# A change to a kernel

A Trainium2 kernel in raw Bass. Each change is traced through the code before it is run; then its result is given, and at the end why.

## The inputs

From the reference program:

~~~python
D_MODEL = 1024
BATCH = 1
SEQ = 256
DEPTH = 2
DA_HEADS = 4
DA_HEAD_DIM = 64
DA_QK_WIDTH = DA_HEADS * 2 * DA_HEAD_DIM
DA_WIDTH = DA_HEADS * 2 * DA_HEAD_DIM
MLA_HEADS = 8
MLA_Q_RANK = 256
MLA_KV_RANK = 128
MLA_NOPE = 64
MLA_ROPE = 32
MLA_V = 64
MLA_QK = MLA_NOPE + MLA_ROPE
MLA_WIDTH = MLA_HEADS * MLA_V
SSM_D_INNER = D_MODEL
SSM_HEAD_DIM = 64
SSM_HEADS = SSM_D_INNER // SSM_HEAD_DIM
SSM_GROUPS = 4
SSM_STATE = 128
SSM_CONV = 4
SSM_CHUNK = 128
SSM_CONV_DIM = SSM_D_INNER + 2 * SSM_GROUPS * SSM_STATE
FFN_DIM = 2816
FFN_CONV = 3
REL_BUCKETS = 32
REL_MAX_DIST = 128
ROPE_THETA = 10000.0
Q_BLOCK = 128
EPS = 1e-6
_IN_SIZES = (DA_QK_WIDTH, DA_QK_WIDTH, DA_WIDTH, MLA_Q_RANK, MLA_KV_RANK, MLA_ROPE,
             SSM_D_INNER, SSM_CONV_DIM, SSM_HEADS, 3 * D_MODEL)
IN_COLS = sum(_IN_SIZES)
_IN_OFFSETS = tuple(int(v) for v in np.cumsum(_IN_SIZES)[:-1])
f32 = jnp.float32
MEM_LEN = 256
HEAD_DIM = 64
N_CONV_GROUPS = 6
CONV_WIDTH = 31
N_Q_HEADS = 6
def setup_inputs(seed=0):
    out = dict(first_inputs(seed))
    for name, value in second_inputs(seed + 1).items():
        if name != "x":
            out[name + "_2"] = value
    return out
def setup_inputs(seed=0):
    import zlib
    import numpy as np
    out = dict(_drawn_inputs(seed))
    spreads = {}
    factors = {'norm_mix': 3.55,
     'norm_ffn': 2.746,
     'da_q_norm': 8.0,
     'da_k_norm': 8.0,
     'da_subln': 7.075,
     'mla_q_a_norm': 8.0,
     'mla_kv_a_norm': 8.0,
     'mla_q_norm': 8.0,
     'mla_k_norm': 8.0,
     'ssm_conv_b': 4.984,
     'ssm_d': 3.295,
     'ssm_norm': 5.755,
     'ffn_conv_b': 3.103,
     'ffn1_norm_2': 5.519,
     'mix_norm_2': 4.972,
     'conv_b_2': 3.063,
     'conv_ln_g_2': 5.706,
     'conv_ln_b_2': 6.28,
     'swa_q_norm_2': 8.0,
     'swa_k_norm_2': 8.0,
     'swa_sinks_2': 36.6,
     'mem_norm_2': 8.0,
     'mem_q_norm_2': 8.0,
     'mem_k_norm_2': 8.0,
     'ffn2_norm_2': 6.052}
    for name, (base, spread) in spreads.items():
        noise = np.random.default_rng([zlib.crc32(name.encode()), seed]).standard_normal(out[name].shape)
        drawn = base * np.exp(spread * noise) if base else spread * noise
        out[name] = __import__('jax').numpy.asarray(drawn.astype(out[name].dtype))
    for name, factor in factors.items():
        out[name] = (out[name] * factor).astype(out[name].dtype)
    return out
~~~

## The kernel

This version passes the check below. Parts that the changes do not touch are left out, as marked.

~~~python
from contextlib import ExitStack
import numpy as np
import concourse.bass as bass
from concourse import mybir
F32 = mybir.dt.float32
I32 = mybir.dt.int32
F32R = mybir.dt.float32r
ALU = mybir.AluOpType
ACT = mybir.ActivationFunctionType
AX = mybir.AxisListType.X
P = 128
T = 256
NC = T // P
D = 1024
KD = D // P
LAYERS = 2
FF = 2816
NJ = FF // P
EPS = 1e-6
NEG = -1e30
RING = 3
TURN = RING if RING % 2 == 0 else 2 * RING
UNIT = KD * P
SLOT = 3 * UNIT
TPS = 24
def proj(kind, *js):
    return [("proj", kind, j) for j in js]
def attention(units, at):
    steps = [("scores", "", 0), ("scores", "", 1)]
    for u in range(units + 2):
        if u < units:
            steps += [("soft", "", u)]
        if 1 <= u <= units:
            steps += [("prob", "", u - 1)]
        if u < len(at):
            steps += at[u]
        if 1 <= u <= units:
            steps += [("turn", "", u - 1)]
        if u + 2 < units:
            steps += [("scores", "", u + 2)]
        if u >= 2:
            steps += [("values", "", u - 2)]
    return steps
def spread(projs, norms, ropes=(), delay=3):
    after = [[] for _ in projs]
    last = {key: projs.index(("proj", *of)) for key, of in norms}
    for key, _ in norms:
# ... lines 48 to 61 left out
XBC_EARLY = 2
FILL_AT = (1, 1, 2, 1, 1, 1, 1, 2, 1, 1, 2, 1, 1, 1, 1, 3, 0, 0)
# ... lines 64 to 66 left out
       + proj("uk", 2 * n, 2 * n + 1) + (proj("va", 2 + n) if n < 2 else proj("uv", 2 * n - 4, 2 * n - 3))
       + Z[2 * n + 1]]
AT1 = deal(proj("xbc", *range(XBC_EARLY, 16)) + proj("gate", *range(8)), FILL_AT)
for u, n in ((7, 0), (11, 1)):
    AT1[u] = [("sq", "sub", n)] + AT1[u]
# ... lines 72 to 77 stand in the diff
                   [(("cq", 0), ("cq", 1)), (("ckv", 0), ("ckv", 0))]
                   + [(("q", n), ("qk", 2 * n + 1)) for n in range(2)]
                   + [(("k", n), ("qk", 2 * n + 5)) for n in range(2)]
# ... lines 81 to 99 stand in the diff
        rest, mixed, n = made[BIAS_EARLY:], [], 0
        for s in out:
            mixed.append(s)
            if s[0] in ("proj", "ada"):
                n += 1
                if n > 6 and n % 2 == 0 and rest:
                    mixed.append(rest.pop(0))
        assert not rest
        out = ada("m0", *range(KD)) + [("trig", "", 0)] + now + [("adat", "m0", 0), ("start", "", 0)] + mixed
# ... lines 109 to 115 stand in the diff
def sigmoids(*pairs):
    return [("sigm", "", n) for n in pairs]
def branch_a(*js):
    return [("branch", "brA", j) for j in js]
# ... lines 120 to 134 left out
AHEAD = 2
def split_units(steps):
    units = []
# ... lines 138 to 146 left out
    after = {early[u]: [] for u in early}
    for u in range(len(units)):
        at = early[u] if u < AHEAD else ("proj" if units[u - AHEAD][-1][0] == "gate" else "branch", *units[u - AHEAD][-1])
        after[at] = after.get(at, []) + [("wsplit", "", u)]
    for at, step in [(("cb", "", 3), ("ysplit", "", 0)), (("y", "", 2), ("xsplit", "", 0)), (("y", "", 4), ("xsplit", "", 1)),
                     (("y", "", 6), ("xsplit", "", 2)), (("branch", "brB", 3), ("xsplit", "", 3))] \
            + [(("branch", "brC", min(k + 1, KD - 1)), ("msplit", "", k)) for k in range(KD)]:
        after[at] = after.get(at, []) + [step]
# ... lines 155 to 170 left out
    [("vt", "mv", 0), ("vt", "mv", 1)] + taps(1, 2),
# ... lines 172 to 176 left out
STEPS2 = (proj("ca", 2) + proj("cg", 2) + [("glu", "", 2)] + proj("cg", 0) + proj("ca", 0) + proj("cg", 1) + taps(2, 0)
          + [("glu", "", 0)] + proj("k", 0) + proj("q", 2) + [("sq", "qb", 0)] + proj("q", 0) + taps(0, 0) + norm2("qb")
          + proj("q", 1) + [("sq", "qa", 0), ("mem", "sum", 0), ("rope", "", 1)] + taps(0, 1) + norm2("qa")
          + proj("v", 0) + proj("qm", 0) + [("rope", "", 0), ("vt", "v", 0), ("vt", "v", 1)]
          + attention(10, IN_ATTENTION)
          + out_part("oa", 6, 7) + [("ln", "", 2)] + out_part("ob", *range(8)) + out_part("oc", *range(8)))
OUT_K = {"oa": (3, 4, 5), "ob": (6, 7), "oc": (0, 1, 2)}
MIX2 = [(kind, j, len(OUT_K[kind]) if step == "out" else 8) for step, kind, j in STEPS2 if step in ("proj", "out")]
def ranges(blocks, first_tile):
    at, t = {}, first_tile
    for kind, j, n in blocks:
# ... lines 188 to 196 stand in the diff
        before = t1
    return marks
def head_of(u):
    return None if u < 8 and u % 2 == 0 else u // 2 if u < 8 else u - 4
def numbered(steps, *wanted):
    return {s: i for i, s in enumerate(s for s in steps if s[0] in wanted)}
class Plan1:
    def __init__(self, layer):
        self.a = steps1a(layer)
        self.units = split_units(STEPS1B)
        self.b = with_splits(STEPS1B, self.units)
        order = self.a + self.b
        self.mix = [(kind, j, j if step == "pad" else WIDTH.get(kind, 8)) for step, kind, j in order
# ... lines 210 to 221 stand in the diff
TILES2, END2 = ranges(MIX2, NJ * TPS)
MIX2_SLOTS = -(-(END2 - NJ * TPS) // TPS)
SLOTS2 = NJ + MIX2_SLOTS + NJ
USED2 = used_marks(MIX2, TILES2, NJ * TPS, (NJ + MIX2_SLOTS) * TPS)
USED2 = {key: (t1 - NJ * TPS, n) for key, (t1, n) in USED2.items()}
BASE1 = [sum(PLANS[i].slots + NJ for i in range(l)) for l in range(LAYERS + 1)]
BASE2 = [BASE1[LAYERS] + l * SLOTS2 for l in range(LAYERS + 1)]
def columns(*fields):
    at, n = {}, 0
    for name, width in fields:
        at[name] = n
# ... lines 233 to 249 left out
def build(nc, A, out):
    ctx = ExitStack()
    with ctx:
        def sb(name, shape, dt=F32):
            return ctx.enter_context(nc.sbuf_tensor(name, shape, dt))
        bank = [ctx.enter_context(nc.psum_tensor(f"bank{i}", [P, 512], F32)) for i in range(8)]
        with nc.sbuf_tensor("ring", [P, RING, SLOT], F32) as ring:
# ... lines 257 to 263 left out
        ones = sb("ones", [P, P])
# ... lines 265 to 272 left out
        cact = sb1("cact", [P, KD, 32])
        mods, acols = sb1("mods", [P, LAYERS, 48]), sb1("acols", [P, LAYERS, 16])
        work = {}
        def open_work(low_views=()):
# ... lines 277 to 279 left out
            with nc.sbuf_tensor(f"work{phases['n']}", [P, SPACE], F32) as work["W"]:
# ... lines 281 to 289 left out
        used = {"at": 0}
        def cut(n, shape=None):
            a = used["at"]
            used["at"] += n
            assert used["at"] <= SPACE, used["at"]
            v = work["W"][:, a:a + n]
            if shape is None:
                return v
            if len(shape) == 2:
                return v.rearrange("p (a b) -> p a b", a=shape[0])
            return v.rearrange("p (a b c) -> p a b c", a=shape[0], b=shape[1])
        sems = {}
        scope, chain, scope_name = [ctx], {}, {"n": 0, "now": ""}
        def S(name):
            if name not in sems:
                sems[name] = scope[-1].enter_context(nc.semaphore(name + scope_name["now"]))
            return sems[name]
        full = [S(f"slot_full{i}") for i in range(RING)]
# ... lines 308 to 331 left out
        class Engine:
            def __init__(self, eng, name):
                self.e, self.sem, self.name = eng, S(name + "_chain"), name
            def link(self, ins):
                chain[self.name] = chain.get(self.name, 0) + 1
                ins.then_inc(self.sem, 1)
                self.e.wait_ge(self.sem, chain[self.name])
        sum_bank = bank[6]
        def next_squares(act, tag, done):
            for j in range(KD):
                if done is not None:
# ... lines 343 to 345 left out
        def next_sum(pe, tag, j):
            pe.wait_ge(S(tag + "_next_squares"), j + 1)
            pe.matmul(sum_bank[:, 0:T], ones[:, :], h[:, j, :], start=j == 0,
                      stop=j == KD - 1).then_inc(S(tag + "_next_sum"), 1)
        def fetch(sp, g):
# ... lines 351 to 363 stand in the diff
                    sp.wait_ge(also, value + (g - first) * step)
                fetch(sp, g)
        def tile(t, base):
            return ring[:, (base + t // TPS) % RING, t % TPS * P:t % TPS * P + P]
        def pieces(tiles, base):
            out, t = [], tiles[0]
            while t < tiles[1]:
                end = min(tiles[1], (t // TPS + 1) * TPS)
                out.append((base + t // TPS, t % TPS * P, (end - t) * P, (t - tiles[0]) * P))
                t = end
            return out
        def need(pe, seen, base, t0, t1):
            for g in range(base + t0 // TPS, base + (t1 - 1) // TPS + 1):
                if g not in seen:
                    seen.add(g)
                    pe.wait_ge(full[g % RING], 16 * (g // RING + 1))
# ... lines 380 to 398 left out
        def norm_dve(dve, v, tag, ps, src, weight, dst, last, hbuf=h, rs=rs_x):
            dve.wait_ge(S(tag + "_rs"), 1)
            refine(dve, v, ps[:, 0:T], rs[:, :], hbuf[:, KD - 1, :], D, S(tag + "_read"), 1)
            for j in range(KD):
                dve.scalar_tensor_tensor(dst[:, j, :], src[:, j, :], weight(j), rs[:, :], ALU.mult,
                                         ALU.mult).then_inc(S(tag + last), 1)
# ... lines 405 to 409 left out
        def ffn_pe(pe, tag, conv, final):
            def narrow_pass(j, half, w_, part, start, stop, waits=()):
                for k in range(KD):
                    for name in waits:
                        pe.wait_ge(S(tag + name), k + 1)
                    c0 = half * UNIT + k * P
# ... lines 416 to 418 left out
            def wide_high(j, half, waits=()):
                for k in range(KD):
                    for name in waits:
                        pe.wait_ge(S(tag + name), k + 1)
                    c0 = half * UNIT + k * P
                    pe.matmul(up_out(j, half, False), w_hi[:, j % 2, c0:c0 + P], hh[:, k, :, :], start=k == 0,
                              stop=False)
            def wide_low(j, half):
                for k in range(KD):
                    c0 = half * UNIT + k * P
# ... lines 429 to 463 left out
            def down(j, n, first=False, last=False):
                pe.wait_ge(S(tag + "_down_lo"), n)
                pe.wait_ge(S(tag + "_g_lo"), n)
                for m_ in range(KD):
                    for p_, (w_, g_) in enumerate(((w_hi, g_hi), (w_hi, g_lo), (w_lo, g_hi))):
                        c0 = 2 * UNIT + m_ * P
                        mm = pe.matmul(acc[m_ // 2][:, m_ % 2 * T:m_ % 2 * T + T], w_[:, j % 2, c0:c0 + P],
                                       g_[:, j % 2, :],
                                       start=first and m_ % 2 == 0 and p_ == 0, stop=last and p_ == 2,
                                       skip_group_check=True)
# ... lines 474 to 493 left out
        def ffn_act(act, a, tag, base, conv):
            def one(j, n, w, peel=False, full_n=None):
                first = 2 if peel else 0
# ... lines 497 to 526 left out
            rounds = (NJ - 3) // TURN
# ... lines 528 to 542 left out
        def ffn_dve(dve, tag, base, conv):
            def one(j, n, w, peel=False, more=True):
# ... lines 545 to 547 left out
                if conv:
                    dve.wait_ge(S(tag + "_part"), n * 2)
                    for half in range(2):
                        dst, src = cv[:, j % 2, half, :], up_out(j, half, conv)
# ... lines 552 to 554 left out
                    for half in range(2):
                        dst, src = cv[:, j % 2, half, :], up_out(j, half, conv)
# ... lines 557 to 559 left out
                else:
                    for half in range(2):
                        dve.wait_ge(S(tag + "_part"), n * 2 + (half - 1))
                        dst = cv[:, j % 2, half, :]
                        dve.tensor_tensor(dst, up_out(j, half, conv)[:, 0:T], dst,
                                          ALU.add).then_inc(S(tag + ("_whole" if half else "_sum_a")), 1)
                    for half in range(2):
                        dve.wait_ge(S(tag + ("_whole" if half else "_sum_a")), n)
                        dst = cv[:, j % 2, half, :]
# ... lines 569 to 581 left out
            rounds = (NJ - 3) // TURN
# ... lines 583 to 589 left out
        def ffn(tag, base, conv, weight, shift, finish, more, load=None, final=None):
# ... lines 591 to 599 left out
            with phase, nc.Block() as block:
                @block.sync
                def _(sp):
# ... lines 603 to 606 left out
                def _(pe):
# ... lines 608 to 612 left out
                def _(act):
# ... lines 614 to 636 left out
                def _(pool):
                    slot = base % RING
                    pool.wait_ge(full[slot], 16 * (base // RING + 1))
                    units = [slice(0, UNIT), slice(UNIT, 2 * UNIT)]
# ... lines 641 to 645 left out
                def _(dve):
# ... lines 647 to 703 left out
        def mixer1(layer):
            plan, base = PLANS[layer], BASE1[layer]
            NSEQ, RSEQ, TSEQ, ASEQ, TILES1, USED1 = plan.nseq, plan.rseq, plan.tseq, plan.aseq, plan.tiles, plan.used
# ... lines 707 to 725 left out
            rows = cut(1024, (2, 512))
# ... lines 727 to 730 left out
            assert used["at"] <= gates_at + 24 * T
            used["at"] = keep
            qk, vat, vbt = cut(8 * T, (8, T)), cut(4 * T, (2, 512)), cut(4 * T, (2, 512))
            cq, ckv = cut(2 * T, (2, T)), cut(T)
            qb, kb = cut(8 * T, (8, T)), cut(8 * T, (8, T))
            probs, pt = cut(1152, (3, 384)), cut(768, (2, 384))
# ... lines 737 to 742 stand in the diff
            NORM = {("cq", 0): (slice(0, P), ones[:, :], cq[:, 0:2, :], 256, "qan"),
                    ("ckv", 0): (slice(0, P), ones[:, :], ckv, 128, "kvan")}
            for n in range(2):
                NORM["q", n] = (slice(0, P), C("ones64", P), qk[:, 2 * n:2 * n + 2, :], 64, "qn")
                NORM["k", n] = (slice(0, P), C("ones64", P), qk[:, 2 * n + 4:2 * n + 6, :], 64, "kn")
                NORM["sub", n] = (slice(0, P), ones[:, :], ya[:, 2 * n:2 * n + 2, :], 128, "subln")
            for n in range(4):
                NORM["mq", n] = (R96, ones[R96, 0:96], qb[R96, 2 * n:2 * n + 2, :], 96, "mqn")
                NORM["mk", n] = (R96, ones[R96, 0:96], kb[R96, 2 * n:2 * n + 2, :], 96, "mkn")
                NORM["ssm", n] = (slice(0, P), ones[:, :], xc[:, 2 * n:2 * n + 2, :], 256, "ssm_norm")
            def flat(ap):
                return ap.rearrange("p a t -> p (a t)") if len(ap.shape) == 3 else ap
            def norm_sq_act(act, key):
                n = NSEQ[key]
                parts, _, src, _, _ = NORM[key]
                if n >= 2:
                    act.wait_ge(S("norm_done"), n - 1)
                w_ = flat(src).shape[-1]
                act.activation(sqb[parts, n % 2, 0:w_], flat(src), ACT.Square).then_inc(S("squares"), 1)
            def norm_sum_pe(pe, key):
                n = NSEQ[key]
                parts, matrix, src, _, name = NORM[key]
                w_ = flat(src).shape[-1]
                row_norm_pe(pe, n, parts, matrix, sqb[parts, n % 2, 0:w_], name in ("qan", "ssm_norm"))
            def norm_rs_act(act, a, key):
                n = NSEQ[key]
                parts, _, src, width, name = NORM[key]
                w_ = T if name in ("qan", "ssm_norm") else flat(src).shape[-1]
# ... lines 771 to 777 left out
            def norm_apply_dve(dve, v, key):
                n = NSEQ[key]
                parts, _, src, width, name = NORM[key]
                dve.wait_ge(S("rs_ready"), n + 1)
                w_ = T if name in ("qan", "ssm_norm") else flat(src).shape[-1]
# ... lines 783 to 795 left out
            order = plan.a + plan.b
# ... lines 797 to 799 left out
            def first_half():
                with nc.Block() as block:
                    @block.sync
                    def _(sp):
                        if layer == 0:
                            sp.dma_start(c_raw, A["c"]).then_inc(S("c_in"), 16)
                            fetch(sp, 0)
                            for n, name in enumerate(("pos1", "pos2")):
                                sp.dma_start(pos_i[:, n, :].bitcast(I32), A[name]).then_inc(S("pos_in"), 16)
                            sp.dma_start(pcol_i.bitcast(I32), A["pos1c"]).then_inc(S("pos_in"), 16)
                            sp.dma_start(relb, A["rel"]).then_inc(S("pos_in"), 16)
                            sp.dma_start(con[:, :], A["con"]).then_inc(S("con_in"), 16)
                            fetch(sp, 1)
                            fetch(sp, 2)
                            sp.dma_start(x[:, :, :], A["x"]).then_inc(S("x_in"), 16)
                            for g in range(3, RING):
                                fetch(sp, g)
# ... lines 817 to 823 stand in the diff
                            pe.wait_ge(S("pool_set"), 3)
                            pe.wait_ge(S("cact_ready"), 1)
                        steps_pe(pe, plan.a)
                    @block.scalar
                    def _(act):
                        a = Engine(act, "act")
                        if layer == 0:
# ... lines 831 to 833 left out
                            act.activation(cact[:, :, 0], c_sig, ACT.Copy).then_inc(S("cact_ready"), 1)
                        steps_act(act, a, plan.a)
                    @block.gpsimd
                    def _(pool):
                        if layer == 0:
                            pool.memset(ones[:, :], 1.0).then_inc(S("pool_set"), 1)
                            pool.memset(eps[:, :], EPS).then_inc(S("pool_set"), 1)
                            pool.memset(cact[:, :, :], 0.0).then_inc(S("pool_set"), 1)
# ... lines 842 to 845 left out
                    def _(dve):
# ... lines 847 to 920 left out
            def ada_pe(pe, pair, k):
                i = ASEQ[pair]
                if k == 0 and i >= 2:
                    pe.wait_ge(S("ada_kept"), i - 1)
                t0, t1 = TILES1[pair, k]
                need(pe, seen, base, t0, t1)
                for r in range(4):
                    t = t0 + 4 * r
                    assert t // TPS == (t + 3) // TPS
                    c0 = t % TPS * P
                    m = pe.matmul(bank[3 + i % 2][32 * r:32 * r + 32, :], cact[:, k, :],
# ... lines 932 to 937 stand in the diff
                eng.wait_ge(S("norm_done"), max(NSEQ[k] for k in keys) + 1)
            units = plan.units
            unit_of = {b: n for n, blocks in enumerate(units) for b in blocks}
            unit_tiles = [(TILES1[blocks[0]][0], TILES1[blocks[-1]][1]) for blocks in units]
            by_pool = lambda n: units[n][0][0] == "gate"
            made = lambda n: len(pieces(unit_tiles[n], base))
# ... lines 944 to 946 left out
            def weights_free(eng, n):
                if n >= AHEAD:
                    eng.wait_ge(S("tiles_used"), USED1[units[n - AHEAD][-1]][0])
            def weights_low(dve, n):
                for i, (g, c0, cols, at) in enumerate(pieces(unit_tiles[n], base)):
                    dve.wait_ge(high_sem(n), high_count(n) + i + 1)
                    dve.tensor_tensor(ring_low[:, g % RING, c0:c0 + cols], ring[:, g % RING, c0:c0 + cols],
                                      w_high[:, n % AHEAD, at:at + cols], ALU.subtract).then_inc(S("w_low"), 1)
            def split_product(pe, b, ps, high, low):
                n, (t0, t1) = unit_of[b], TILES1[b]
                first = b in (("out", 0), ("gate", 8))
# ... lines 958 to 963 left out
                order = [(p_, k) for p_ in range(3) for k in wide] if b != ("out", 0) else \
                    [(p_, k) for k in wide for p_ in range(3)]
                waited = False
                for i, (p_, k) in enumerate(order):
# ... lines 968 to 970 left out
                    if first and p_ < 2:
                        name = ("m_" if b[0] == "out" else "h_") + ("low" if p_ else "high")
                        pe.wait_ge(S(name), k + 1)
                    c0 = (t0 + k - unit_tiles[n][0]) * P
                    g, r0 = (base + (t0 + k) // TPS) % RING, (t0 + k) % TPS * P
                    w_ = ring_low[:, g, r0:r0 + P] if p_ == 2 else w_high[:, n % AHEAD, c0:c0 + P]
                    m = pe.matmul(ps, w_, (low if p_ == 1 else high)[:, k, :], start=i == 0, stop=i == len(order) - 1)
# ... lines 978 to 988 stand in the diff
                        if ASEQ[kind] == 0 and layer == 0:
                            pe.wait_ge(S("con_in"), 16)
                        if i >= 1:
                            pe.wait_ge(S("tp_free"), i)
                        for b_ in range(4):
                            m = pe.transpose(bank[5][:, b_ * P:b_ * P + P], rows[:, ASEQ[kind] % 2, b_ * P:b_ * P + P],
                                             C("ident", P))
                        m.then_inc(S("tp_ready"), 1)
                    elif step in ("proj", "branch"):
                        t0, t1 = TILES1[kind, j]
# ... lines 999 to 1044 left out
                        m.then_inc(S("tiles_used"), USED1[kind, j][1])
# ... lines 1046 to 1055 left out
                    elif step == "vt":
                        i = TSEQ[step, kind, j]
                        pe.wait_ge(S("pj_free"), 1 + (pj_index["va", 3] if kind == "va" else pj_index["uv", 3]))
                        if i >= 1:
                            pe.wait_ge(S("tp_free"), i)
                        src = vaf if kind == "va" else vbf
                        for b_ in range(4):
                            m = pe.transpose(bank[5][:, b_ * P:b_ * P + P], src[:, b_, j * P:j * P + P], C("ident", P))
                        m.then_inc(S("tp_ready"), 1)
                    elif step == "scores":
# ... lines 1066 to 1072 stand in the diff
                        if j < 8:
                            hd, rows_ = j // 2, slice(64 * (j % 2), 64 * (j % 2) + 64)
                            q_, k_ = qk[rows_, hd, :], qk[rows_, 4 + hd, :]
                        else:
                            q_, k_ = qb[R96, j - 8, :], kb[R96, j - 8, :]
# ... lines 1078 to 1080 left out
                    elif step == "turn" and head_of(j) is not None:
                        i = TSEQ[step, kind, j]
                        pe.wait_ge(S("prob_ready"), head_of(j) + 1)
                        pe.wait_ge(S("tp_free"), i)
# ... lines 1085 to 1087 left out
                        m.then_inc(S("tp_ready"), 1)
                    elif step == "values" and head_of(j) is not None:
                        n = head_of(j)
                        pe.wait_ge(S("tp_free"), turned(n) + 1)
# ... lines 1092 to 1102 left out
                        pe.matmul(ov[out_rows, 0:T], v_[0], pt[:, n % 2, 0:T], start=True, stop=False,
                                  skip_group_check=True)
                        pe.matmul(ov[out_rows, P:T], v_[1], pt[:, n % 2, T:T + P], start=False, stop=True,
                                  skip_group_check=True).then_inc(S("pv_done"), 1)
                    elif step == "dt" and j == 1:
                        i = TSEQ[step, kind, j]
                        pe.wait_ge(S("w_ready"), 1)
                        pe.wait_ge(S("tp_free"), i)
# ... lines 1111 to 1113 left out
                        m.then_inc(S("tp_ready"), 1)
                    elif step == "xt":
                        i = TSEQ[step, kind, j]
                        pe.wait_ge(S("tp_free"), i)
                        c, first = (j // 2, 4 * (j % 2)) if j < 4 else (0, 8)
                        pe.wait_ge(S("xc_silu"), (first + 4) // 2)
# ... lines 1120 to 1122 left out
                        m.then_inc(S("tp_ready"), 1)
                    elif step == "cb":
                        if j == 0:
                            pe.wait_ge(S("xc_silu"), 8)
                            pe.wait_ge(S("tp_free"), TSEQ["xt", "", 4] + 1)
# ... lines 1128 to 1147 left out
                    elif step == "y":
# ... lines 1149 to 1155 left out
                        for hh in range(2):
                            r = 2 * j + hh
                            out_rows, cols = slice(64 * hh, 64 * hh + 64), slice(64 * r, 64 * r + 64)
                            M = seg[:, j % 2, hh, :]
                            pe.matmul(ov[out_rows, 0:P], xt[:, 0, cols], M[:, 0:P], start=True, stop=True,
                                      skip_group_check=True)
                            pe.matmul(ov[out_rows, P:T], xt[:, 1, cols], M[:, P:T], start=True, stop=False,
                                      skip_group_check=True)
                            m = pe.matmul(ov[out_rows, P:T], prev[:, r // 4, r % 4 * 64:r % 4 * 64 + 64],
                                          cme[:, j % 2, hh, :], start=False, stop=True, skip_group_check=True)
# ... lines 1166 to 1169 left out
            def steps_act(act, a, steps):
                for step, kind, j in steps:
                    if step == "trig":
                        trig_act(act)
                        act.wait_ge(S("x_in"), 16)
# ... lines 1175 to 1181 stand in the diff
                            act.wait_ge(S("tp_ready"), TSEQ[[s for s in TSEQ if s[0] == "adat"][i - 2]] + 1)
                        act.activation(rows[:, i % 2, :], bank[3 + i % 2][:, :], ACT.Copy).then_inc(S("ada_kept"), 1)
                    elif step == "proj":
                        i = pj_index[kind, j]
                        act.wait_ge(S("tiles_used"), USED1[kind, j][0])
# ... lines 1187 to 1189 left out
                        dst = {"qk": lambda: qk[:, j, :], "va": lambda: vaf[:, j, :], "cq": lambda: cq[:, j, :],
# ... lines 1191 to 1193 left out
                        act.activation(dst[0:m_rows, :], bank[i % 2][0:m_rows, 0:T], ACT.Copy).then_inc(S("pj_free"), 1)
                    elif step == "sq":
                        blocks = {"q": [("qk", 2 * j + 1)], "k": [("qk", 2 * j + 5)], "cq": [("cq", 1)],
                                  "ckv": [("ckv", 0)], "mq": [("uq", 2 * j + 1)], "mk": [("uk", 2 * j + 1)]}
                        if kind in blocks:
                            act.wait_ge(S("pj_free"), pj_index[blocks[kind][0]] + 1)
# ... lines 1200 to 1206 left out
                    elif step == "vt":
                        i = TSEQ[step, kind, j]
                        act.wait_ge(S("tp_ready"), i + 1)
                        act.activation((vat if kind == "va" else vbt)[:, j, :], bank[5][:, :],
                                       ACT.Copy).then_inc(S("tp_free"), 1)
# ... lines 1212 to 1217 left out
                    elif step == "turn" and head_of(j) is not None:
                        n = head_of(j)
                        act.wait_ge(S("tp_ready"), TSEQ[step, kind, j] + 1)
                        if n >= 2:
                            act.wait_ge(S("pv_done"), n - 1)
                        act.activation(pt[:, n % 2, 0:384], bank[5][:, 0:384], ACT.Copy).then_inc(S("tp_free"), 1)
                    elif step == "values" and head_of(j) is not None:
                        n = head_of(j)
                        if n < 4 or n % 2:
                            o = n if n < 4 else 4 + (n - 4) // 2
                            act.wait_ge(S("pv_done"), n + 1)
                            act.activation((ya if n < 4 else yb)[:, o % 4, :], bank[6 + o % 2][:, 0:T],
                                           ACT.Copy).then_inc(S("ov_free"), 1)
                    elif step == "wsplit" and not by_pool(j):
                        weights_free(act, j)
                        for g, c0, cols, at in pieces(unit_tiles[j], base):
                            act.wait_ge(full[g % RING], 16 * (g // RING + 1))
                            act.activation(w_high[:, j % AHEAD, at:at + cols], ring[:, g % RING, c0:c0 + cols],
                                           ACT.Copy).then_inc(high_sem(j), 1)
                    elif step == "ysplit":
                        for n, src in enumerate((ya, yb)):
                            act.activation(flat(y_high[:, 4 * n:4 * n + 4, :]), flat(src),
                                           ACT.Copy).then_inc(S("y_high"), 1)
                    elif step == "xsplit":
                        norm_ready(act, ("ssm", j))
                        act.activation(flat(xc_high[:, 2 * j:2 * j + 2, :]), flat(xc[:, 2 * j:2 * j + 2, :]),
                                       ACT.Copy).then_inc(S("xc_high"), 1)
                    elif step == "msplit":
                        act.wait_ge(S("merged"), KD + j + 1)
                        act.activation(merged_high[:, j, :], merged[:, j, :], ACT.Copy).then_inc(S("m_high"), 1)
# ... lines 1248 to 1261 left out
                    elif step == "dt" and j == 0:
# ... lines 1263 to 1265 left out
                        act.activation(dtt[HR, :], dtt[HR, :], ACT.Ln, bias=ones[HR, 0:1]).then_inc(S("dt_ln"), 1)
# ... lines 1267 to 1269 left out
                    elif step == "dt" or step == "xt":
                        i = TSEQ[step, kind, j]
                        act.wait_ge(S("tp_ready"), i + 1)
# ... lines 1273 to 1278 left out
                        ins.then_inc(S("tp_free"), 1)
                    elif step == "cb":
                        act.wait_ge(S("st_ready"), j + 1)
                        act.activation(prev[:, j, :], bank[6][:, 0:T], ACT.Copy).then_inc(S("st_free"), 1)
# ... lines 1283 to 1289 left out
                                       bank[3 + j % 2][:, :].rearrange("p (a t) -> p a t", a=2)[:, :, P:T],
                                       ACT.Exp).then_inc(S("ec_done"), 1)
            def steps_dve(dve, v, steps):
                for step, kind, j in steps:
                    if step == "trig":
# ... lines 1295 to 1300 stand in the diff
                        at, pair = ada_of(kind)
                        dve.wait_ge(S("tp_ready"), TSEQ[step, kind, j] + 1)
                        if layer == 0:
                            dve.wait_ge(S("params_in"), 32)
                        m_ = mods[:, at, 16 * pair:16 * pair + 16]
                        v.link(dve.tensor_copy(m_.rearrange("p (r b) -> p r b", r=4),
                                               bank[5][:, :].rearrange("p (b r c) -> p r b c", b=4, r=4)[:, :, :, 0]))
                        dve.tensor_tensor(m_, m_, pars[at][:, PAR1["ada_b"] + 16 * pair:PAR1["ada_b"] + 16 * pair + 16],
                                          ALU.add).then_inc(S("mod_ready"), 1)
                        dve.wait_ge(S("mod_ready"), ASEQ[kind] + 1)
                        if pair != 1:
                            nw, c0 = (("norm_mix", 8), None, ("norm_ffn", 0))[pair]
# ... lines 1313 to 1315 left out
                        dve.nop().then_inc(S("tp_free"), 1)
# ... lines 1317 to 1346 left out
                    elif step == "soft":
                        dve.wait_ge(S("sc_ready"), j + 1)
                        if j >= 3 and head_of(j - 3) is not None:
                            dve.wait_ge(S("tp_ready"), turned(head_of(j - 3)) + 1)
# ... lines 1351 to 1382 left out
                    elif step == "xsplit":
                        dve.wait_ge(S("xc_high"), j + 1)
                        pair = slice(2 * j, 2 * j + 2)
# ... lines 1386 to 1446 left out
                        dve.wait_ge(S("tiles_used"), USED1[kind, j][0])
# ... lines 1448 to 1462 left out
            xt = cut(2048, (2, 1024))
# ... lines 1464 to 1474 left out
            with nc.Block() as block:
                @block.sync
                def _(sp):
                    stream_loop(sp, base + plan.a_slots, base + plan.slots + RING, S("tiles_used"),
                                TPS * (plan.a_slots - RING + 1), TPS)
                @block.tensor
                def _(pe):
# ... lines 1482 to 1486 left out
                def _(act):
# ... lines 1488 to 1491 left out
                def _(pool):
# ... lines 1493 to 1519 left out
                def _(dve):
                    steps_dve(dve, Engine(dve, "dve"), plan.b)
                    dve.wait_ge(S("br_free"), len(br_index))
        def mixer2(layer):
# ... lines 1524 to 1526 left out
            qk, vf, vt = cut(4 * T, (4, T)), cut(T), cut(T, (2, P))
# ... lines 1528 to 1540 left out
            NORM = {"mk": (mk, ["mkn", "mkn"]), "qa": (qk[:, 0:2, :], ["qn", "qn"]),
# ... lines 1542 to 1553 left out
            def glu_dve(dve, v, b_):
                sem = S("taps%d" % b_)
# ... lines 1556 to 1574 left out
            with nc.Block() as block:
                @block.sync
                def _(sp):
                    stream_loop(sp, base + NJ + RING, base + NJ + MIX2_SLOTS + RING, S("tiles_used"), TPS, TPS)
                @block.tensor
                def _(pe):
                    for step, kind, j in STEPS2:
# ... lines 1582 to 1597 left out
                            m.then_inc(S("tiles_used"), USED2[kind, j][1])
# ... lines 1599 to 1616 left out
                            m.then_inc(S("tiles_used"), USED2[kind, j][1])
# ... lines 1618 to 1666 left out
                        elif step == "values":
# ... lines 1668 to 1684 left out
                            pe.matmul(ov[out_rows, 0:T], v_[0], pt[:, j % 2, 0:T], start=True, stop=False,
                                      skip_group_check=True)
# ... lines 1687 to 1704 left out
                def _(act):
# ... lines 1706 to 1712 left out
                    for step, kind, j in STEPS2:
# ... lines 1714 to 1716 left out
                        elif step == "proj":
                            i = pj[kind, j]
                            act.wait_ge(S("tiles_used"), USED2[kind, j][0])
                            dst = {"mk": lambda: mk[:, j, :], "mv": lambda: mvf[:, j, :],
# ... lines 1721 to 1864 left out
                            dve.wait_ge(S("tiles_used"), USED2[kind, j][0])
# ... lines 1866 to 1888 left out
        for layer in range(LAYERS):
# ... lines 1890 to 1908 left out
        for layer in range(LAYERS):
# ... lines 1910 to 1926 left out
def pad_to(w, rows=None, cols=None):
# ... lines 1928 to 1934 left out
        dst[s] = np.stack(flat[s * TPS:(s + 1) * TPS], 1).reshape(P, SLOT)
# ... lines 1936 to 1939 left out
    plan = PLANS[l]
    w = I["w_in"][l]
    cut = np.cumsum([0, 512, 512, 512, 256, 128, 32, 1024, 2048, 16, 3072])
# ... lines 1943 to 1954 left out
    for pair in "m0", "m1", "m2", "n0":
        if (pair, 0) in plan.tiles:
            w_ = I["ada_w"][l + (pair[0] == "n")][:, 2048 * int(pair[1]):2048 * int(pair[1]) + 2048]
            source[pair] = tiles_of(w_).transpose(1, 0, 2, 3)
    tiles = [np.zeros((n, P, P), np.float32) if kind == "" else source[kind][:, j] for kind, j, n in plan.mix]
# ... lines 1960 to 1991 left out
    cut = np.cumsum([0, 384, 384, 384, 128, 128, 256])
    ca, cg, q, k, v, qm = (w[:, a:b] for a, b in zip(cut[:-1], cut[1:]))
    mkv = I["w_mem_kv_2"][l]
    pairs = [h_ for i in range(3) for h_ in (i, 3 + i)]
# ... lines 1996 to 2000 left out
    tiles = (ffn_tiles(I["ffn1_w1_2"][l], I["ffn1_w3_2"][l], I["ffn1_w2_2"][l])
             + [source["out"][list(OUT_K[kind]), j] if kind in OUT_K else source[kind][:, j] for kind, j, n in MIX2]
             + [np.zeros(((NJ + MIX2_SLOTS) * TPS - END2, P, P), np.float32)]
             + ffn_tiles(I["ffn2_w1_2"][l], I["ffn2_w3_2"][l], I["ffn2_w2_2"][l]))
# ... lines 2005 to 2055 left out
def layout(I):
    I = {k: np.asarray(v) for k, v in I.items()}
    feat = lambda a: np.ascontiguousarray(a.reshape(T, KD, P).transpose(2, 1, 0))
    A = {"x": feat(I["x"][0]), "c": np.ascontiguousarray(I["c"][0].reshape(KD, P).T),
         "rel": np.ascontiguousarray(np.broadcast_to(I["rel_bias"].reshape(1, 128), (P, 128))),
         "con": constants()}
    for n, key in (("pos1", "positions"), ("pos2", "positions_2")):
        A[n] = np.ascontiguousarray(np.broadcast_to(I[key][0][None], (P, T)))
# ... lines 2064 to 2084 left out
~~~

## The check

Each version is built for the chip and then run in the instruction-level simulator with its race detector on. The run must end, and the outputs must be finite and agree with the reference within bounds. A version can fail by a data race, a semaphore race, a deadlock, NaN or inf, wrong values, a read of memory that it has not written, or a refusal by the build. The simulator fills memory that was never written with NaN and refuses most reads of bytes that still belong to an earlier tile.

## Change 1, to the kernel above

~~~diff
--- before.py
+++ after.py
@@ -72,6 +72,9 @@
     AT1[u + 1] = AT1[u + 1] + [("sum", "sub", n), ("rs", "sub", n)]
 def ada(pair, *ks):
     return [("ada", pair, k) for k in ks]
+BY_VECTOR = ((), ("m1", "m2"))
+def column_steps(layer, pair):
+    return ([("adas", pair, 0)] if pair in BY_VECTOR[layer] else []) + [("adat", pair, 0)]
 def steps1a(layer):
     early = proj("cq", 0, 1) + proj("ckv", 0) + proj("krdt", 0) + proj("qk", *range(8)) + proj("va", 0, 1)
     steps = spread(early + MLA + proj("xbc", *range(XBC_EARLY)),
@@ -81,19 +84,25 @@
                    + [(("m" + c, n), ("u" + c, 2 * n + 1)) for n in range(4) for c in "qk"],
                    [(("m" + c, n), (c, n)) for n in range(4) for c in "qk"])
     pairs = ["m1", "m2"] + (["n0"] if layer + 1 < LAYERS else [])
-    chunks = [c for pair in pairs for c in [ada(pair, k) for k in range(KD)]]
-    chunks = [c + ([("adat", c[0][1], 0)] if c[0][2] == KD - 1 else []) for c in chunks]
+    chunks = [("ada", pair, k) for pair in pairs for k in range(KD)]
     total = sum(WIDTH.get(s[1], 8) for s in steps if s[0] == "proj")
-    out, t, given = [], 0, 0
+    out, t, given, due = [], 0, 0, []
     for s in steps:
         out.append(s)
         if s[0] == "proj":
             t += WIDTH.get(s[1], 8)
+            if due and t >= due[0][0]:
+                out += column_steps(layer, due.pop(0)[1])
             if t % 4 == 0:
                 while given < -(-len(chunks) * t // total):
-                    out += chunks[given]
+                    out.append(chunks[given])
                     given += 1
+                    if given % KD == 0:
+                        due.append((t + 24, chunks[given - 1][1]))
     assert given == len(chunks)
+    units = [list(at) for at in AT1]
+    for _, pair in due:
+        units[1] += column_steps(layer, pair)
     if layer == 0:
         made = [("bias", "", b) for b in range(1, BUCKETS)]
         now, out = made[:BIAS_EARLY], out
@@ -109,7 +118,7 @@
     else:
         out = [("start", "", 0)] + out
     return (out + [("pad", "", 4), ("vt", "va", 0), ("vt", "va", 1), ("vt", "vb", 0), ("vt", "vb", 1)]
-            + attention(16, AT1))
+            + attention(16, units))
 BUCKETS = 32
 BIAS_EARLY = 4
 GATES = deal(proj("gate", *range(8, 24)), GATES_AT)
@@ -188,9 +197,9 @@
         at[kind, j] = (t, t + n)
         t += n
     return at, t
-def used_marks(blocks, tiles, first_tile, end):
+def used_marks(blocks, tiles, first_tile, end, skipped=()):
     marks, before = {}, first_tile
-    real = [b for b in blocks if b[0] != ""]
+    real = [b for b in blocks if b[0] not in ("", *skipped)]
     for kind, j, n in real:
         t1 = tiles[kind, j][1] if (kind, j, n) != real[-1] else end
         marks[kind, j] = (t1, t1 - before)
@@ -210,12 +219,16 @@
                     if step in ("proj", "branch", "pad", "ada")]
         self.tiles, self.end = ranges(self.mix, 0)
         self.slots = -(-self.end // TPS)
-        self.used = used_marks(self.mix, self.tiles, 0, self.slots * TPS)
+        self.used = used_marks(self.mix, self.tiles, 0, self.slots * TPS, BY_VECTOR[layer])
         self.a_slots = max(self.tiles[kind, j][1] for step, kind, j in self.a if step in ("proj", "ada")) // TPS + RING
+        self.chunks = [s[1:] for s in order if s[0] == "ada" and s[1] in BY_VECTOR[layer]]
+        self.summed = self.chunks and (self.tiles[self.chunks[0]][0] // TPS, (self.tiles[self.chunks[-1]][1] - 1) // TPS)
+        firsts = [self.tiles[c][0] // TPS for c in self.chunks] + [self.summed[1] + 1 if self.chunks else 0]
+        self.slots_done = dict(zip(self.chunks, [b - a for a, b in zip(firsts, firsts[1:])]))
         self.nseq = {s[1:]: i for s, i in numbered(order, "sq").items()}
         self.rseq = {s[1:]: i for s, i in numbered(order, "rope").items()}
         self.aseq = {s[1]: i for s, i in numbered(order, "adat").items()}
-        turns = [s for s in order if s[0] in ("adat", "vt", "xt") or s == ("dt", "", 1)
+        turns = [s for s in order if s[0] in ("adas", "adat", "vt", "xt") or s == ("dt", "", 1)
                  or s[0] == "turn" and head_of(s[2]) is not None]
         self.tseq = {s: i for i, s in enumerate(turns)}
 PLANS = [Plan1(l) for l in range(LAYERS)]
@@ -351,13 +364,14 @@
             sp.dma_start(ring[:, g % RING, :], A["w"][g]).then_inc(full[g % RING], 16)
         def stream_loop(sp, first, last, sem, value, step, also=None):
             rounds = (last - first) // RING
-            with sp.Fori(0, rounds) as i:
-                for u in range(RING):
-                    sp.wait_ge(sem, i * (RING * step) + (value + u * step))
-                    if also is not None:
-                        sp.wait_ge(also, i * (RING * step) + (value + u * step))
-                    sp.dma_start(ring[:, (first + u) % RING, :], A["w"][bass.ds(i * RING + (first + u), 1)]
-                                 ).then_inc(full[(first + u) % RING], 16)
+            if rounds > 0:
+                with sp.Fori(0, rounds) as i:
+                    for u in range(RING):
+                        sp.wait_ge(sem, i * (RING * step) + (value + u * step))
+                        if also is not None:
+                            sp.wait_ge(also, i * (RING * step) + (value + u * step))
+                        sp.dma_start(ring[:, (first + u) % RING, :], A["w"][bass.ds(i * RING + (first + u), 1)]
+                                     ).then_inc(full[(first + u) % RING], 16)
             for g in range(first + rounds * RING, last):
                 sp.wait_ge(sem, value + (g - first) * step)
                 if also is not None:
@@ -737,6 +751,7 @@
             xh = cut(2 * (T + 3), (2, T + 3))
             nm, sm, rc = cut(4, (2, 2)), cut(4, (2, 2)), cut(4, (2, 2))
             ropet, tmp256 = cut(512), cut(T)
+            ada_acc = cut(2 * 2048, (2, 2048))
             def p1(name, j=0, parts=slice(0, P)):
                 return par[parts, PAR1[name] + j:PAR1[name] + j + 1]
             R96 = slice(0, 96)
@@ -817,7 +832,16 @@
                             for n in range(2):
                                 sp.dma_start(pars[n][:, 0:NPAR1], A["par1"][n]).then_inc(S("params_in"), 16)
                         clear_stale(sp)
-                        stream_loop(sp, base + RING, base + plan.a_slots, S("tiles_used"), TPS, TPS)
+                        if not plan.summed:
+                            stream_loop(sp, base + RING, base + plan.a_slots, S("tiles_used"), TPS, TPS)
+                            return
+                        first, last = plan.summed
+                        stream_loop(sp, base + RING, base + RING + first, S("tiles_used"), TPS, TPS)
+                        for s in range(first, last + 1):
+                            sp.wait_ge(S("tiles_used"), (s + 1) * TPS)
+                            sp.wait_ge(S("tiles_summed"), s - first + 1)
+                            fetch(sp, base + RING + s)
+                        stream_loop(sp, base + RING + last + 1, base + plan.a_slots, S("tiles_used"), (last + 2) * TPS, TPS)
                     @block.tensor
                     def _(pe):
                         if layer == 0:
@@ -932,6 +956,21 @@
                                   ring[:, (base + t // TPS) % RING, c0:c0 + 4 * P], start=k == 0, stop=k == KD - 1,
                                   skip_group_check=True)
                 m.then_inc(S("tiles_used"), USED1[pair, k][1])
+            by_vector = BY_VECTOR[layer]
+            def chunk_dve(dve, v, pair, k):
+                n = by_vector.index(pair)
+                acc_ = ada_acc[:, n, :]
+                for g, c0, cols, at in pieces(TILES1[pair, k], base):
+                    dve.wait_ge(full[g % RING], 16 * (g // RING + 1))
+                    dst, w_ = acc_[:, at:at + cols], ring[:, g % RING, c0:c0 + cols]
+                    if k == 0:
+                        v.link(dve.tensor_scalar(dst, w_, cact[:, k, 0:1], None, ALU.mult))
+                    else:
+                        v.link(dve.scalar_tensor_tensor(dst, w_, cact[:, k, 0:1], dst, ALU.mult, ALU.add))
+                if plan.slots_done[pair, k]:
+                    dve.nop().then_inc(S("tiles_summed"), plan.slots_done[pair, k])
+                if k == KD - 1:
+                    dve.nop().then_inc(S("ada_made"), 1)
             def ada_of(pair):
                 return (layer + (pair[0] == "n")), int(pair[1])
             def norm_ready(eng, *keys):
@@ -978,11 +1017,23 @@
                 m.then_inc(S("tiles_used"), USED1[b][1])
             def steps_pe(pe, steps):
                 for step, kind, j in steps:
+                    if step == "ada" and kind in BY_VECTOR[layer]:
+                        continue
                     if step == "ada":
                         if (kind, j) == ("m0", 6):
                             for k in range(KD):
                                 next_sum(pe, "s", k)
                         ada_pe(pe, kind, j)
+                    elif step == "adas":
+                        i, n = TSEQ[step, kind, j], by_vector.index(kind)
+                        pe.wait_ge(S("ada_made"), n + 1)
+                        if i >= 1:
+                            pe.wait_ge(S("tp_free"), i)
+                        for r in range(4):
+                            m = pe.matmul(bank[5][32 * r:32 * r + 32, :], ones[:, 0:32],
+                                          ada_acc[:, n, 512 * r:512 * r + 512], start=True, stop=True,
+                                          skip_group_check=True)
+                        m.then_inc(S("tp_ready"), 1)
                     elif step == "adat":
                         i = TSEQ[step, kind, j]
                         pe.wait_ge(S("ada_kept"), ASEQ[kind] + 1)
@@ -1066,7 +1117,8 @@
                         if j >= 2:
                             pe.wait_ge(S("pre_done"), j - 1)
                         if j == 0:
-                            pe.wait_ge(S("ada_kept"), len(ASEQ))
+                            if layer == 0:
+                                pe.wait_ge(S("ada_kept"), len(ASEQ))
                             norm_ready(pe, ("q", 0), ("q", 1), ("k", 0), ("k", 1))
                         if j == 8:
                             pe.wait_ge(S("rope_done"), 8)
@@ -1175,7 +1227,13 @@
                         next_squares(act, "s", None)
                     elif step == "start":
                         start_act(act, a)
-                    elif step == "adat":
+                    elif step == "adas":
+                        i, n = ASEQ[kind], TSEQ[step, kind, j]
+                        act.wait_ge(S("tp_ready"), n + 1)
+                        act.activation(rows[:, i % 2, :], bank[5][:, :], ACT.Copy).then_inc(S("tp_free"), 1)
+                        act.wait_ge(S("tp_free"), n + 1)
+                        act.nop().then_inc(S("ada_kept"), 1)
+                    elif step == "adat" and kind not in by_vector:
                         i = ASEQ[kind]
                         act.wait_ge(S("tiles_used"), USED1[kind, KD - 1][0])
                         if i >= 2:
@@ -1295,6 +1353,8 @@
                         trig_dve(dve, v)
                     elif step == "bias":
                         bias_dve(dve, j)
+                    elif step == "ada" and kind in by_vector:
+                        chunk_dve(dve, v, kind, j)
                     elif step == "start":
                         start_dve(dve, v)
                     elif step == "adat":
~~~

### Trace

1. Hunks in order.
 - New `BY_VECTOR = ((), ("m1", "m2"))` and `column_steps`: layer 1 sums two pairs on the vector engine, layer 0 none.
 - `steps1a`: `adat` no longer follows the eighth chunk; it goes to `due` at `t + 24`, and leftovers go to `units[1]`. `attention` takes `units`.
 - `used_marks` skips vector pairs; `Plan1` gains `chunks`, `summed`, `slots_done`; `adas` joins TSEQ.
 - `stream_loop` is guarded for zero rounds.
 - `ada_acc`, 4096 floats per partition, is cut from the work space.
 - The sync stream also waits on `tiles_summed` for summed slots.
 - `chunk_dve`, PE `adas` into bank 5, and the activation `adas` into `rows` are added.
 - `scores` 0 keeps its `ada_kept` wait in layer 0 only.

2. Layer 0, the new chunk schedule. `pairs` is m1, m2, n0 (layer + 1 = 1 < 2), so there are 24 chunks. With m0 the `adat` order is m0:0, m1:1, m2:2, n0:3, so `len(ASEQ)` is 4. `column_steps(0, ...)` gives only `adat`, since `BY_VECTOR[0]` is empty.

3. Where do the three delayed `adat` steps land? Chunk number 24 is given only when `-(-24 * t // total)` reaches 24, which needs t > 23/24 of `total`. Less than total/24 tiles remain after that. For n0 to leave `due` inside the loop, 24 more tiles must follow, so `total` would have to exceed 576. The early list is 2 + 1 + 1 + 8 + 2 = 14 blocks. MLA can hold at most uq 8, uk 8, va 2 and uv 4, and at most 8 more if the unprinted `Z` holds z blocks; xbc adds 2. That is at most 46 blocks, and at 8 tiles each 368. So fewer than 16 tiles follow the last chunk. The flush also precedes the append in the same trip. The n0 entry therefore remains in `due` after the loop.

4. m1 and m2 in layer 0. Chunks 8 and 16 fall near one third and two thirds of `total`. Their columns come 24 tiles later, or in `units[1]` if the flush does not reach them. An earlier hazard would be bank reuse: `ada_pe` for n0 (i = 3, bank 4) waits for `ada_kept` at least 2, which is m1's copy. For any `total` near the bound, m1's copy precedes n0's first chunk. A smaller total only tightens this and does not affect n0 itself.

5. n0's place. `units[1] += column_steps(layer, pair)` puts `("adat", "n0", 0)` at the end of `units[1]`, after the blocks of `AT1[1]`. In `attention` the list begins `scores 0, scores 1`. Then u = 0 gives `soft 0`, `at[0]`, `scores 2`; u = 1 gives `soft 1`, `prob 0`, `at[1]`. So n0's `adat` comes after `scores 0` on every engine that walks `plan.a`.

6. PE at `scores 0` in layer 0. The printed code is `if j == 0: if layer == 0: pe.wait_ge(S("ada_kept"), len(ASEQ))`, a wait for 4. Who increments `ada_kept`? The scalar queue does so in `adat`, one per pair (`.then_inc(S("ada_kept"), 1)`), and in `adas`, which layer 0 never has. m0, m1 and m2 bring it to 3. The fourth comes from n0's `adat`.

7. Can the scalar engine reach n0's `adat` while PE stands at `scores 0`? Each engine walks the same list in order. Ahead of n0 lie the projections dealt to the first units, `xbc` 2 onward by `FILL_AT = (1, 1, ...)`. For each, the scalar code runs `act.wait_ge(S("tiles_used"), USED1[kind, j][0])`. That mark is the cumulative end tile of the block. PE adds it only when it executes that projection (`m.then_inc(S("tiles_used"), ...)`), which follows `scores 0` in PE's own stream. The marks are cumulative and the block lies after the whole opening list and the pad, so no earlier increment reaches the value.
 The body of `deal` is not printed. Even if unit 0 got nothing, `AT1[1]` itself stands before the appended `adat`, and a dealt projection there closes the same loop.

8. The cycle, closed. PE waits at `scores 0` for `ada_kept` of 4. The fourth count needs the scalar engine past the wait for `xbc` 2's tiles. Those tiles need PE past `scores 0`. Nothing else raises either semaphore. Before the change `adat` n0 stood right behind its last chunk, ahead of `scores 0`; the move broke that order while the layer 0 wait stayed. The scope of `S(...)` does not help, since all of this lies in one `first_half` block.

9. Does anything fail sooner? In layer 0 `plan.summed` is an empty list, so sync takes the plain `stream_loop` and returns. `firsts` becomes `[0]` and `slots_done` an empty dict without indexing `summed`. The new cut costs 16 KiB; `SPACE` and several cuts are not printed, so its assert cannot be totalled.

10. The layer 1 parts, briefly. In `chunk_dve` operands are fp32 SBUF with a `[P, 1]` scalar, and `v.link` waits after each instruction, so the accumulation is ordered. Its `nop` increments follow those waits, so they mark completed sums. `cact` was written in layer 0 and sits outside the work space.

11. PE `adas` waits `ada_made` before reading `ada_acc`, and `tp_free` before overwriting bank 5. The four 32-partition outputs lie in distinct quadrants, each `start=True`; the Trainium skill states that such clears act per bank and quadrant, so they do not disturb one another. The scalar `adas` waits `tp_free` of n + 1, its own completed copy, before raising `ada_kept`. Layer 1's `scores 0` has no `ada_kept` wait, so the cycle is absent there.

12. Weighing. The layer 0 cycle is certain on every schedule and is met before layer 1 runs. The unprinted space total is the remaining chance of an earlier refusal. The forecast is a deadlock between the tensor and scalar queues at `scores 0` of layer 0.

Verdict before the run: it deadlocks (chance of passing: 4 in 100).

### Result

The version deadlocked.

~~~text
DeadlockException: Deadlock detected!
simulate(): machine quiescent with 21 timeline(s) still parked — deadlock:
  core 0 I-1332: parked on SemWait { wait: SyncWait { sync_type: semaphore, id: 139, ant_name: Some("max_ready_1"), wait_mode: sem_ge_imm, wait_value: Some(1), wait_reg: None }, receive_overhead_ns: 8 }
  core 0 I-16508: parked on SemWait { wait: SyncWait { sync_type: semaphore, id: 108, ant_name: Some("tiles_used_1"), wait_mode: sem_ge_reg, wait_value: None, wait_reg: Some("SP_tmp_83") }, receive_overhead_ns: 0 }
  core 0 I-2141: parked on SemWait { wait: SyncWait { sync_type: semaphore, id: 124, ant_name: Some("sc_ready_1"), wait_mode: sem_ge_imm, wait_value: Some(1), wait_reg: None }, receive_overhead_ns: 7 }
[cut]
~~~

## Trying a fix

Steps 5, 6 and 8 hold. `sc_ready_1` at 1 is `soft` 0 waiting for `scores` 0; `max_ready_1` at 1 likely parks the scalar queue in `soft` 0, before step 7's wait; `tiles_used_1` parks sync. The repair puts layer 0's n0 `adat` before `attention`.

~~~diff
--- before.py
+++ after.py
@@ -103,5 +103,8 @@
     units = [list(at) for at in AT1]
     for _, pair in due:
-        units[1] += column_steps(layer, pair)
+        if layer == 0:
+            out += column_steps(layer, pair)
+        else:
+            units[1] += column_steps(layer, pair)
     if layer == 0:
         made = [("bias", "", b) for b in range(1, BUCKETS)]
~~~

All four layer 0 `adat` steps now stand before `scores` 0 in every queue, so `ada_kept` reaches 4 and bank 4 is copied out first. The order m0, m1, m2, n0 and its counts stay. No space is added. Layer 1 is unchanged: its `scores` 0 has no such wait, and `adas` uses bank 5. The remaining risk is layer 1, which the deadlock hid: `tiles_summed` against the ring, and `rows` or `ada_acc` against left-out overlays. Chance of passing: 84 in 100.

The patched version passed the check.

By the code, layer 0's four `adat` steps now precede `scores` 0; the run shows that the deadlock is gone and that layer 1's sums pass the check too. The patched version was not run on a chip. The patch cures the fault. It gives up placing layer 0's leftover columns inside attention; their 24-tile delay is cut short at the end of the projections. Layer 1 keeps the whole change. The reading of `max_ready_1` guesses at `soft` lines left out. The printed part of the message does not show the tensor queue's wait for `ada_kept`; that link rests on the code and on the patch, which moves only layer 0's leftover `adat` steps.

## Why change 1 failed

The deciding rule is from the code: each queue walks one list in order, so a step that raises a count must not stand where its queue can reach it only after another queue has passed the wait for that count. Before the change each `adat` followed its pair's eighth chunk, ahead of `attention`, and this order protected the wait for `len(ASEQ)`. A chip would hang too: the Trainium skill's page on hangs names an unsatisfiable set of semaphore waits as a cause.

The trace in hindsight. The forecast was right. Steps 5 and 6 decided it: n0's `adat` falls after `scores` 0, while the wait for 4 stays. Recounted: 4 pairs; 46 blocks of 8 give 368 tiles, and 368/24 is under 16, below the 24 needed.

Steps 7, 8 and 12 are incomplete: they stop the scalar queue at the `tiles_used` wait of `xbc` 2, but `soft` 0 precedes every unit's blocks, so that queue likely stops sooner, and the vector queue joins the circle. The second link of step 7 leaned on the unprinted `deal`; step 3's bound leaned on partly unprinted `MLA` and `Z`.

The result settles the space doubt of step 9, since the build finished, and the patched version ran the layer 1 parts without a fault.

To carry over. When a change delays steps in one list that all queues walk, place the leftover steps against every wait that counts their increments, and check that no queue must pass that wait, directly or through another queue, to reach them.
